# A change to a kernel

A Trainium2 kernel in Tile. Each change is traced through the code before it is run; then its result is given, and at the end why.

## The inputs

From the reference program:

~~~python
D_MODEL = 2048
BATCH = 1
SEQ = 256
DEPTH = 1
HEAD_DIM = 128
A_HEADS = D_MODEL // (2 * HEAD_DIM)
A_WIDTH = A_HEADS * HEAD_DIM
DILATED_PAIRS = ((128, 1), (512, 4), (2048, 16))
BLK = 128
ROPE_THETA = 500000.0
A_ROT_DIM = HEAD_DIM // 4
B_HEADS = D_MODEL // (2 * HEAD_DIM)
MLA_Q_RANK = D_MODEL // 4
MLA_KV_RANK = D_MODEL // 4
MLA_NOPE = 128
MLA_ROPE = 64
MLA_V = 128
B_WIDTH = B_HEADS * MLA_V
MIX_WIDTH = A_WIDTH + B_WIDTH
IN_SPLITS = [A_WIDTH, 2 * A_WIDTH, 3 * A_WIDTH, 3 * A_WIDTH + MLA_Q_RANK,
             3 * A_WIDTH + MLA_Q_RANK + MLA_KV_RANK]
IN_COLS = 3 * A_WIDTH + MLA_Q_RANK + MLA_KV_RANK + MLA_ROPE
PEER_HEADS = 8
PEER_N_KEYS = 128
PEER_N_EXPERTS = PEER_N_KEYS ** 2
PEER_TOPK = 16
PEER_KEY_DIM = 256
PEER_CHUNK = 128
DN_ALPHA = (2 * DEPTH) ** 0.25
DN_BETA = (8 * DEPTH) ** -0.25
kernel_name = 'hybrid_dilated_mla_peer_block'
_first_inputs = setup_inputs
_narrow_inputs = setup_inputs
~~~

The reference program's inputs, by name, type and shape:

~~~text
x: float32 [1, 256, 2048]
c: float32 [1, 2048]
w_ada: float32 [1, 2048, 12288]
b_ada: float32 [1, 12288]
w_in: float32 [1, 2048, 4160]
g_q_lat: float32 [1, 512]
g_kv_lat: float32 [1, 512]
w_uq: float32 [1, 512, 1536]
w_uk: float32 [1, 512, 1024]
w_uv: float32 [1, 512, 1024]
g_out_a: float32 [1, 1024]
g_out_b: float32 [1, 1024]
w_o: float32 [1, 2048, 2048]
ln1_g: float32 [1, 2048]
ln1_b: float32 [1, 2048]
w_pq: float32 [1, 2048, 2048]
sub_key_1: float32 [1, 128, 128]
sub_key_2: float32 [1, 128, 128]
u_table: float32 [1, 16384, 2048]
v_table: float32 [1, 16384, 2048]
ln2_g: float32 [1, 2048]
ln2_b: float32 [1, 2048]
~~~

## The kernel

This version passes the check below. Parts that the changes do not touch are left out, as marked.

~~~python
import itertools
from contextlib import ExitStack
import numpy as np
import concourse.bass as bass
import concourse.tile as tile
from concourse import mybir
from concourse._compat import with_exitstack
F32 = mybir.dt.float32
F32R = mybir.dt.float32r
BF16 = mybir.dt.bfloat16
U32 = mybir.dt.uint32
AF = mybir.ActivationFunctionType
ALU = mybir.AluOpType
AX = mybir.AxisListType
PSUM = bass.MemoryType.PSUM
DRAM = bass.MemoryType.DRAM
P = 128
T = 256
D = 2048
KC = D // P
NKEY = 128
HEADS = 8
TOPK = 16
ALPHA = 2.0 ** 0.25
NEG = -1.0e30
LOWEST = -3.4e38
C_IDENT, C_IOTA = 0, 128
C_COSA, C_SINA, C_COSB, C_SINB = 256, 288, 320, 384
C_NEGA, C_CNT, C_NEGB = 448, 832, 1216
C_END = 1600
V_BADA, V_GQ, V_GKV, V_GOUT = 0, 96, 100, 104
V_C = 120
V_END = 136
F32_PIECES = (4, 3, 2, 3)
PULLS = (2, 1, 1, 3, 0, 1, 1, 1, 3, 1, 0, 1)
PULL_WO = (2, 3, 0, 1, 1, 1, 1, 1, 0, 0, 1, 2)
WO_ORDER = ((0, 2), (0, 3), (1, 2), (1, 3), (1, 1), (0, 0), (1, 0), (0, 1), (2, 0), (2, 1), (2, 2), (2, 3))
IN_ORDER = (
# ... lines 39 to 43 left out
LT_SLOT = (8, 4)
RAW_RING = (0, 1, 2)
PULL_PQ = (4, 4, 0, 0, 2, 0, 0, 5, 6, 0, 2, 0)
Q_FIRST = 2
EARLY = 10.4
LATE = 6
PULL_U = (2.32, 2.23, 1.88, 1.67, 1.83, 2.15, 2.15, 2.41, 2.57, 2.53, 2.28, 2.75, 2.72, 3.19, 2.79, 3.42)
SH1, SC1, G1, SH2, SC2, G2 = 0, 16, 32, 48, 64, 80
@with_exitstack
def tile_hybrid_peer_block(ctx: ExitStack, tc: tile.TileContext, a, out):
    nc = tc.nc
    base = ctx.enter_context(tc.tile_pool(name="base", bufs=1))
    stream = ctx.enter_context(tc.tile_pool(name="stream", bufs=2))
    dram = ctx.enter_context(tc.tile_pool(name="dram", bufs=1, space=DRAM))
    psum = ctx.enter_context(tc.tile_pool(name="psum", bufs=2, space=PSUM))
    def bank(tag, name):
        return psum.tile([P, 512], F32, tag=tag, name=name, bufs=4 if tag == "mm" else 2)
    def banks8(name):
        return [bank(("mm", "mm", "mm", "mm", "tr", "tr", "sm", "sm")[i], f"{name}{i}") for i in range(8)]
    def bcast_row(dst, src_row):
        n = dst.shape[-1]
        nc.sync.dma_start(dst, bass.AP(tensor=src_row.tensor, offset=src_row.offset, ap=[[0, P], [1, n]]))
    def load_piece(src, name, pool=None):
        raw = (pool or stream).tile([P, 4, 512], F32, tag="raw", name=f"raw_{name}", bufs=1 if pool else 3)
        nc.sync.dma_start(raw, src)
        return raw
    ready = {}
    def prepare(src, name):
        ready[name] = piece(src, name)
    def piece(src, name, pool=None):
        if name in ready:
            return ready.pop(name)
        raw = load_piece(src, name, pool)
        parts = []
        for j in range(2):
            hi = stream.tile([P, 2, 512], F32R, tag="hi", name=f"hi_{name}_{j}", bufs=4)
            nc.scalar.copy(hi, raw[:, 2 * j:2 * j + 2, :])
            lo = stream.tile([P, 2, 512], F32R, tag="lo", name=f"lo_{name}_{j}", bufs=4)
            nc.vector.tensor_sub(lo, raw[:, 2 * j:2 * j + 2, :], hi.bitcast(F32))
            parts.append((hi, lo))
        return parts
    def natural_mm(pss, src, k0, name, first, last):
        for j, (hi, lo) in enumerate(piece(src, name)):
            for th in range(2):
                ts = slice(th * P, (th + 1) * P)
                for i in range(2):
                    k = k0 + 2 * j + i
                    mm3(pss[th], act_hi[:, k, ts], act_lo[:, k, ts], hi[:, i, :], lo[:, i, :],
                        start=first and j == 0 and i == 0, stop=last and j == 1 and i == 1)
    def transposed_mm(pss, src, k0, name, first, last):
        for j, (hi, lo) in enumerate(piece(src, name)):
            for e in range(4):
                es = slice(e * P, (e + 1) * P)
                for i in range(2):
                    k = k0 + 2 * j + i
                    mm3(pss[e], hi[:, i, es], lo[:, i, es], act_hi[:, k, :], act_lo[:, k, :],
                        start=first and j == 0 and i == 0, stop=last[e] and j == 1 and i == 1)
    def stacked_mm(pss, src, k0, name, first, last):
        for j, (hi, lo) in enumerate(piece(src, name)):
            hi, lo = (w.rearrange("p a (b n) -> p (a b) n", n=2 * P) for w in (hi, lo))
            for e in range(2):
                es = slice(e * P, (e + 1) * P)
                for i in range(4):
                    k = k0 + 4 * j + i
                    nc.tensor.matmul(pss[e], hi[:, i, es], act[:, k], start=first and j == 0 and i == 0, stop=False)
                    nc.tensor.matmul(pss[e][:, 1], lo[:, i, es], act_hi[:, k, :], start=False,
                                     stop=last and j == 1 and i == 3)
    def mm3(o, sh, sl, mh, ml, start, stop):
        nc.tensor.matmul(o, sh, mh, start=start, stop=False)
        nc.tensor.matmul(o, sh, ml, start=False, stop=False)
        nc.tensor.matmul(o, sl, mh, start=False, stop=stop)
    def natural_f32(pss, src, act, name):
        raw = stream.tile([P, 4, 512], F32, tag="raw", name=f"raw_{name}", bufs=3)
        nc.sync.dma_start(raw, src)
        for th in range(2):
            for i in range(4):
                nc.tensor.matmul(pss[th], act[:, i, th * P:(th + 1) * P], raw[:, i, :], start=i == 0, stop=i == 3)
    def transposed_f32(pss, src, act, name):
        raw = stream.tile([P, 4, 512], F32, tag="raw", name=f"raw_{name}", bufs=3)
        nc.sync.dma_start(raw, src)
        for e in range(4):
            for i in range(4):
                nc.tensor.matmul(pss[e][:, :T], raw[:, i, e * P:(e + 1) * P], act[:, i, :], start=i == 0, stop=i == 3)
    def split(hi, lo, src):
        nc.scalar.copy(hi, src)
        nc.vector.tensor_sub(lo, src, hi.bitcast(F32))
    uid = [0]
    last_rstd = [None]
    def rstd_of(pool, var, n, eps):
        uid[0] += 1
        ve = pool.tile([P, n], F32, tag=f"rs_ve{n}", name=f"rs_ve{uid[0]}", bufs=1)
        nc.vector.tensor_scalar(ve, var, eps, None, op0=ALU.add)
        r = pool.tile([P, n], F32, tag=f"rs_r{n}", name=f"rs_r{uid[0]}", bufs=4)
        nc.scalar.activation(r, ve, AF.Sqrt)
        nc.vector.reciprocal(r, r)
        t = pool.tile([P, n], F32, tag=f"rs_t{n}", name=f"rs_t{uid[0]}", bufs=1)
# ... lines 140 to 144 left out
    def ln_stats(pool, src, eps=1e-5):
        uid[0] += 1
        st = pool.tile([P, 4, 6], F32, tag="ln_st", name=f"ln_st{uid[0]}", bufs=2)
        for i in range(4):
            nc.vector.bn_stats(st[:, i, :], src[:, i * 512:(i + 1) * 512])
        mv = pool.tile([P, 2], F32, tag="ln_mv", name=f"ln_mv{uid[0]}", bufs=2)
        nc.vector.bn_aggr(mv, st)
        return mv, rstd_of(pool, mv[:, 1:2], 1, eps)
    def normalise(dst, src, mv, r):
        nc.vector.tensor_scalar(dst, src, mv[:, 0:1], r, op0=ALU.subtract, op1=ALU.mult)
    ident = base.tile([P, P], F32, name="ident")
    cols = base.tile([P, V_END], F32, name="cols")
    cb = base.tile([P, D], F32, name="cb")
    ones = base.tile([P, P], F32, tag="iota", name="ones")
    nc.vector.memset(ones, 1.0)
    modc = base.tile([P, 96], F32, name="modc")
    modh = base.tile([P, 96], F32, name="modh")
    act = base.tile([P, KC, 2, T], F32R, tag="act", name="act")
    act_hi, act_lo = act[:, :, 0, :], act[:, :, 1, :]
    x1_d = dram.tile([2, P, D], F32, name="x1_d")
    g_d = dram.tile([16, P, NKEY, 16], F32, name="g_d")
    row_d = dram.tile([D], F32, name="row_d")
    def ada(pool, tag, bufs, j):
        w = pool.tile([P, D], F32, tag=tag, name=f"ada{j}", bufs=bufs).rearrange("p (z n) -> p z n", z=2)
        nc.sync.dma_start(w, a["w_ada"][j].rearrange("p (z n) -> p z n", z=2))
        for z in range(2):
            nc.vector.scalar_tensor_tensor(w[:, z, :], w[:, z, :], 1.0, cb[:, z * 1024:(z + 1) * 1024], op0=ALU.mult,
                                           op1=ALU.mult, accum_out=(modc, modh)[z][:, j:j + 1])
    def ada_bias(j0, n):
        one = 1.0 if (SC1 <= j0 < G1 or SC2 <= j0 < G2) else 0.0
        m = modc[:, j0:j0 + n]
        nc.vector.tensor_add(m, m, modh[:, j0:j0 + n])
        nc.vector.scalar_tensor_tensor(m, m, one, cols[:, j0:j0 + n], op0=ALU.add, op1=ALU.add)
    def spread_row(pool, col0, dst):
        ps = bank("sm", "spread")
        nc.tensor.transpose(ps[:16, :P], modc[:, col0:col0 + 16], ident)
        rowt = pool.tile([16, P], F32, name="rowt")
        nc.scalar.copy(rowt, ps[:16, :P])
        nc.sync.dma_start(row_d.rearrange("(c p) -> c p", p=P), rowt)
        bcast_row(dst, row_d)
    def spread_cols(dst, src, name):
        for g in range(4):
            ps = bank("tr", f"{name}_ps{g}")
            for i in range(4):
                dg = stream.tile([P, 2, 512], F32, tag="lo", name=f"{name}_dg{g}_{i}", bufs=4)[:, 0, :P]
                nc.vector.tensor_scalar(dg, ident, src[:, 4 * g + i:4 * g + i + 1], None, op0=ALU.mult)
                nc.tensor.matmul(ps[:, i * P:(i + 1) * P], ones, dg, start=True, stop=True)
            nc.scalar.copy(dst[:, g * 512:(g + 1) * 512], ps)
    def scale_rows(dst, src, r):
        nc.scalar.activation(dst, src, AF.Identity, scale=r)
    with tc.tile_pool(name="front", bufs=1) as front:
        def ada_rest():
            for j in range(G1, SH2):
                ada(front, "ada", 2, j)
                yield
            ada_bias(G1, 16)
            for kg in range(4):
                for i in range(4):
                    for j0 in (SH2, SC2):
                        ada(front, "ada", 2, j0 + 4 * kg + i)
                        yield
                for j0 in (SH2, SC2):
                    ada_bias(j0 + 4 * kg, 4)
        rest = ada_rest()
        def ada_pull(n):
            for _ in range(n):
                next(rest, None)
        pss = {}
        def w_o_piece(step):
            n, kg = WO_ORDER[step]
            order = [k for m, k in WO_ORDER if m == n]
            if kg == order[0]:
                pss[n] = [bank("mm", f"wo_ps{n}_{th}") for th in range(2)]
            natural_mm(pss[n], a["w_o"][n, kg], 4 * kg, f"wo{n}_{kg}", kg == order[0], kg == order[3])
            if 4 <= step < 11:
                n, kg = WO_ORDER[step + 1]
                prepare(a["w_o"][n, kg], f"wo{n}_{kg}")
        with tc.tile_pool(name="mix", bufs=1) as mix, ExitStack() as attn_pool:
            proj = mix.tile([P, 2, 4096], F32, name="proj")
            xnT = mix.tile([P, KC, T], F32, tag="b16", name="xnT")
            xn = []
            nc.sync.dma_start(cols, a["cols"])
            nc.sync.dma_start(ident, a["consts"][:, C_IDENT:C_IDENT + P])
            for th in range(2):
                xt = mix.tile([P, D], F32, tag=f"xt{th}", name=f"xn{th}")
                nc.sync.dma_start(xt, a["x"][th])
                xn.append(xt)
            nc.scalar.activation(cols[:, V_C:V_C + KC], cols[:, V_C:V_C + KC], AF.Silu)
            spread_cols(cb, cols[:, V_C:V_C + KC], "c")
            for th in range(2):
                mv, r = ln_stats(mix, xn[th])
                normalise(xn[th], xn[th], mv, r)
                for g in range(4):
                    ps = bank("tr", f"xnT_ps{th}_{g}")
                    for i in range(4):
                        dc = 4 * g + i
                        nc.tensor.transpose(ps[:, i * P:(i + 1) * P], xn[th][:, dc * P:(dc + 1) * P], ident)
                    nc.scalar.copy(xnT[:, 4 * g:4 * g + 4, th * P:(th + 1) * P], ps.rearrange("p (c t) -> p c t", c=4))
            def modulate(kg, h, kw, half):
                hs = slice(2 * half, 2 * half + 2)
                ks = slice(4 * kg + 2 * half, 4 * kg + 2 * half + 2)
                for j0 in (SH1, SC1):
                    ada_bias(j0 + 4 * kg + 2 * half, 2)
                for i in range(2 * half, 2 * half + 2):
                    dc = 4 * kg + i
                    nc.scalar.activation(h[:, i, :], xnT[:, dc, :], AF.Identity, bias=modc[:, SH1 + dc:SH1 + dc + 1],
                                         scale=modc[:, SC1 + dc:SC1 + dc + 1])
                split(act_hi[:, ks, :], act_lo[:, ks, :], h[:, hs, :])
                for i in range(2 * half, 2 * half + 2):
                    for th in range(2):
                        nc.tensor.matmul(kr_ps[th][:, :64], h[:, i, th * P:(th + 1) * P], kw[:, i, :],
                                         start=(kg == 0 and i == 0), stop=(kg == 3 and i == 3))
            kr_ps = [bank("sm", f"kr_ps{th}") for th in range(2)]
            def w_in_pieces(kg, ns, act):
                pss = [[bank("mm" if z < 2 else "tr", f"win_ps{kg}_{n}_{th}") for th in range(2)]
                       for z, n in enumerate(ns)]
                srcs = []
                for n in ns:
                    if (kg, n) in first:
                        srcs.append(first[kg, n])
                        continue
                    pool = RAW_RING[(8 * kg + n) % len(RAW_RING)] if kg < 3 else 0
                    pool = (None, early_a, early_b)[pool]
                    load = load_piece if n < F32_PIECES[kg] else piece
                    srcs.append(load(a["w_in"][kg, n], f"win{kg}_{n}", pool))
                for half in range(2):
                    for n, ps, src in zip(ns, pss, srcs):
                        for th in range(2):
                            ts = slice(th * P, (th + 1) * P)
                            for i in range(2 * half, 2 * half + 2):
                                if n < F32_PIECES[kg]:
                                    nc.tensor.matmul(ps[th], act[:, i, ts], src[:, i, :], start=i == 0, stop=i == 3)
                                else:
                                    hi, lo = src[half]
                                    k = 4 * kg + i
                                    mm3(ps[th], act_hi[:, k, ts], act_lo[:, k, ts], hi[:, i % 2, :], lo[:, i % 2, :],
                                        start=i == 0, stop=i == 3)
                for n, ps in zip(ns, pss):
                    for th in range(2):
                        dst = proj[:, th, n * 512:(n + 1) * 512]
                        if kg == 0:
                            nc.scalar.copy(dst, ps[th])
                        else:
                            nc.vector.tensor_add(dst, dst, ps[th])
            first = {}
            def ada_in(kg, m):
                j = (SH1, SC1)[m % 2] + 4 * kg + m // 2
                where = (m // 2 % 2) if kg else (0, 2, 1, 0)[m // 2]
                if where == 0:
                    return ada(front, "ada", 2, j)
                if where == 1:
                    return ada(mix, f"xt{m % 2}", 1, j)
                return ada((early_a, early_b)[m % 2], "raw", 1, j)
            def group_start(kg):
                h = mix.tile([P, 4, T], F32, tag="hmod", name=f"hmod{kg}")
                kw = mix.tile([P, 4, 64], F32, tag="kw", name=f"kw{kg}")
                nc.sync.dma_start(kw, a["w_kr"][kg])
                for half in range(2):
                    modulate(kg, h, kw, half)
                return h
            early_pools = ExitStack()
            early_a = early_pools.enter_context(tc.tile_pool(name="early_a", bufs=1))
            early_b = early_pools.enter_context(tc.tile_pool(name="early_b", bufs=1))
            for m in range(4):
                ada_in(0, m)
            for n in range(2):
                first[0, n] = load_piece(a["w_in"][0, n], f"win0_{n}")
            for m in range(4, 8):
                ada_in(0, m)
            for kg in range(3):
                h = group_start(kg)
                m = 0
                for ns in IN_ORDER[kg]:
                    w_in_pieces(kg, ns, h)
                    while m < ns[-1] + 1:
                        ada_in(kg + 1, m)
                        m += 1
            early_pools.close()
            hmod3 = group_start(3)
            attn = attn_pool.enter_context(tc.tile_pool(name="attn", bufs=1))
            cst = mix.tile([P, C_END - C_COSA], F32, name="cst")
            def cc(off, n):
                return cst[:, off - C_COSA:off - C_COSA + n]
            def t384(tag, name):
                return attn.tile([P, 384], F32, tag=tag, name=name, bufs=2)
            def rope(view, nh, half, c_cos, c_sin, name):
                x1 = view[:, :, :, 0:half]
                x2 = view[:, :, :, half:2 * half]
                cos = cc(c_cos, 2 * half).rearrange("p (t f) -> p t f", t=2).unsqueeze(2)
                sin = cc(c_sin, 2 * half).rearrange("p (t f) -> p t f", t=2).unsqueeze(2)
                cos = cos.broadcast_to([P, 2, nh, half])
                sin = sin.broadcast_to([P, 2, nh, half])
                tmp = []
                for j, tag in enumerate(("sm", "e", "pt")):
                    t = t384(tag, f"rope_{name}{j}")
                    tmp.append(t[:, :2 * nh * half].rearrange("p (t h f) -> p t h f", t=2, h=nh))
# ... lines 341 to 346 left out
            def attend(qk_mm, scale, neg, cnt, v, o_cols, name):
# ... lines 348 to 350 left out
                mx = mix.tile([P, 4], F32, tag="mx", name=f"mx_{name}", bufs=2)
# ... lines 352 to 378 left out
            def head_t(src_cols, name, tag):
                ps = bank("tr", f"hT_{name}")
                for i in range(2):
                    for th in range(2):
                        c0 = src_cols + i * P
                        nc.tensor.transpose(ps[:, (2 * i + th) * P:(2 * i + th + 1) * P], proj[:, th, c0:c0 + P], ident)
                t = attn.tile([P, 2, T], F32, tag=tag, name=f"hT_{name}", bufs=2)
                nc.scalar.copy(t, ps.rearrange("p (h t) -> p h t", h=2))
                return t
            def row_norm(c0, n, name):
                ms = mix.tile([P, 2], F32, tag="ms", name=f"ms_{name}", bufs=2)
                for th in range(2):
                    nc.scalar.activation(junk[:, :n], proj[:, th, c0:c0 + n], AF.Square, accum_out=ms[:, th:th + 1])
                nc.vector.tensor_scalar(ms, ms, 1.0 / n, None, op0=ALU.mult)
                r = rstd_of(mix, ms, 2, 1e-6)
                done = last_rstd[0]
                for th in range(2):
                    if n == 1024 and th == 0:
                        nc.vector.tensor_scalar(proj[:, th, c0:c0 + n], proj[:, th, c0:c0 + n], r[:, th:th + 1], None,
                                                op0=ALU.mult)
                    else:
                        scale_rows(proj[:, th, c0:c0 + n], proj[:, th, c0:c0 + n], r[:, th:th + 1])
                return done
            def to_cols(lt, c0, gcol, name):
                for g in range(2):
                    ps = bank("tr", f"{name}_ps{g}")
                    for i in range(2):
                        for th in range(2):
                            c = c0 + (2 * g + i) * P
                            nc.tensor.transpose(ps[:, (2 * i + th) * P:(2 * i + th + 1) * P], proj[:, th, c:c + P],
                                                ident)
                    for i in range(2):
                        c = 2 * g + i
                        nc.scalar.activation(lt[:, c, :], ps[:, 2 * i * P:(2 * i + 2) * P], AF.Identity,
                                             scale=cols[:, gcol + c:gcol + c + 1])
            def to_operand(c0, slot, gcol, name):
                to_cols(lt_kv, c0, gcol, name)
                split(act_hi[:, slot:slot + 4, :], act_lo[:, slot:slot + 4, :], lt_kv)
            def natural(src, act, dst, name):
                pss = [bank("mm", f"{name}_ps{th}") for th in range(2)]
                if name in LAT_F32:
                    natural_f32(pss, src, act, name)
                else:
                    natural_mm(pss, src, LT_SLOT[act is lt_kv], name, True, True)
                for th in range(2):
                    nc.scalar.copy(dst[:, th, :], pss[th])
            def transposed(src, act, dst, name):
                pss = [bank("mm", f"{name}_ps{e}") for e in range(4)]
                if name in LAT_F32:
                    transposed_f32(pss, src, act, name)
                else:
                    transposed_mm([ps[:, :T] for ps in pss], src, LT_SLOT[act is lt_kv], name, True, [True] * 4)
                for e in range(4):
                    nc.scalar.copy(dst[:, e, :], pss[e][:, :T])
            xa = mix.tile([P, D], F32, tag="xt0", name="vb")
            vb = xa.rearrange("p (t n) -> p t n", t=2)
            xb = mix.tile([P, D], F32, tag="xt1", name="qr_lt")
# ... lines 436 to 438 left out
            qk4 = mix.tile([P, KC, T], F32, tag="b16", name="qk4")
            qn, kn, qrT, lt_q = (qk4[:, 4 * j:4 * j + 4, :] for j in range(4))
            def latents():
                w_in_pieces(3, (6, 7), hmod3)
                ada_pull(PULLS[0])
                krd = mix.tile([P, 2, 2, 64], F32, tag="kw", name="krd")
                for th in range(2):
                    nc.scalar.copy(krd[:, th, 0, :], kr_ps[th][:, :64])
                nc.sync.dma_start(cst, a["consts"][:, C_COSA:])
                for n in (0, 2, 4):
                    w_in_pieces(3, (n,), hmod3)
                    ada_pull(PULLS[1])
                rope(krd[:, :, 0:1, :], 1, 32, C_COSB, C_SINB, "kr")
                nc.vector.tensor_copy(krd[:, :, 1, :], krd[:, :, 0, :])
                ps = bank("tr", "krT_ps")
                for th in range(2):
                    nc.tensor.transpose(ps[:, th * P:(th + 1) * P], krd[:, th].rearrange("p j e -> p (j e)"), ident)
                krT = attn.tile([P, T], F32, name="krT")
                nc.scalar.copy(krT, ps[:, :T])
                for c0, gcol, lt, name in ((3072, V_GQ, lt_q, "q"), (3584, V_GKV, lt_kv, "kv")):
                    row_norm(c0, 512, name)
                    to_cols(lt, c0, gcol, f"lt_{name}")
                    slot = LT_SLOT[lt is lt_kv]
                    split(act_hi[:, slot:slot + 4, :], act_lo[:, slot:slot + 4, :], lt)
                return krT
            def heads_a_in(hp):
                return head_t(hp * 256, f"q{hp}", "qT"), head_t(1024 + hp * 256, f"k{hp}", "kT")
            def heads_a(hp, qkT=None):
                qT, kT = qkT or heads_a_in(hp)
                for i in range(2):
                    h = 2 * hp + i
                    def qk(ps):
                        nc.tensor.matmul(ps[:, 0:128], qT[:, i, 0:128], kT[:, i, 0:128], start=True, stop=True)
                        nc.tensor.matmul(ps[:, 128:384], qT[:, i, 128:256], kT[:, i, :], start=True, stop=True)
                    attend(qk, 128.0 ** -0.5, cc(C_NEGA, 384), cc(C_CNT, 384),
                           lambda kb: proj[:, kb, 2048 + h * P:2048 + (h + 1) * P],
                           slice(h * P, (h + 1) * P), f"a{h}")
            def heads_b(h):
                i = h % 4
                def qk(ps):
                    rs = slice(64 * (h % 2), 64 * (h % 2) + 64)
                    nc.tensor.matmul(ps[:, 0:128], qn[:, i, 0:128], kn[:, i, 0:128], start=True, stop=False)
                    nc.tensor.matmul(ps[:, 0:128], qrT[rs, h // 2, 0:128], krT[rs, 0:128], start=False, stop=True)
                    nc.tensor.matmul(ps[:, 128:384], qn[:, i, 128:256], kn[:, i, :], start=True, stop=False)
                    nc.tensor.matmul(ps[:, 128:384], qrT[rs, h // 2, 128:256], krT[rs, :], start=False, stop=True)
                attend(qk, 192.0 ** -0.5, cc(C_NEGB, 384), None, lambda kb: vb[:, kb, h * P:(h + 1) * P],
                       slice(1024 + h * P, 1024 + (h + 1) * P), f"b{h}")
            def rope_a(n):
                rope(proj[:, :, n * 512:(n + 1) * 512].rearrange("p t (h e) -> p t h e", h=4), 4, 16,
                     C_COSA, C_SINA, f"a{n}")
# ... lines 489 to 540 left out
        with tc.tile_pool(name="res", bufs=1) as res:
            r1 = res.tile([P, 2, D], F32, name="r1")
            for th in range(2):
                nc.sync.dma_start(r1[:, th, :], a["x"][th])
            g1b = res.tile([P, D], F32, name="g1b")
            spread_cols(g1b, modc[:, G1:G1 + KC], "g1")
            lng = res.tile([P, D], F32, name="lng")
            lnb = res.tile([P, D], F32, name="lnb")
            st1 = res.tile([P, 2, 4, 6], F32, name="st1")
            st2 = res.tile([P, 2, 4, 6], F32, name="st2")
            def residual(n, th, ps):
                cs = slice(n * 512, (n + 1) * 512)
                tmp = res.tile([P, 512], F32, tag="wo_t", name=f"wo_t{n}_{th}", bufs=2)
                nc.vector.tensor_mul(tmp, ps, g1b[:, cs])
                nc.vector.scalar_tensor_tensor(r1[:, th, cs], r1[:, th, cs], ALPHA, tmp, op0=ALU.mult, op1=ALU.add)
                nc.vector.bn_stats(st1[:, th, n, :], r1[:, th, cs])
# ... lines 557 to 567 left out
            kept = [res.tile([P, 4, 2, 512], F32R, tag=f"kept{j}", name=f"kept{j}") for j in range(2)]
            parts = []
            for kg in range(4):
                raw = stream.tile([P, 4, 512], F32, tag="raw", name=f"raw_wo3_{kg}", bufs=3)
                nc.sync.dma_start(raw, a["w_o"][3, kg])
                for j in range(2):
                    if kg < 2:
                        hi, lo = kept[kg][:, 2 * j], kept[kg][:, 2 * j + 1]
                    else:
                        hi = stream.tile([P, 2, 512], F32R, tag="hi", name=f"hi_wo3_{kg}_{j}", bufs=4)
                        lo = stream.tile([P, 2, 512], F32R, tag="lo", name=f"lo_wo3_{kg}_{j}", bufs=4)
                    split(hi, lo, raw[:, 2 * j:2 * j + 2, :])
                    parts.append((hi, lo))
            def last_columns(th):
                ps = bank("mm", f"wo_ps3_{th}")
                ts = slice(th * P, (th + 1) * P)
                for k in range(KC):
                    hi, lo = parts[k // 2]
                    mm3(ps, act_hi[:, k, ts], act_lo[:, k, ts], hi[:, k % 2, :], lo[:, k % 2, :], start=k == 0,
                        stop=k == KC - 1)
                residual(3, th, ps)
            chain = []
            def norm_of(st, name):
                mv = res.tile([P, 2], F32, tag="mv", name=f"mv_{name}", bufs=4)
                nc.vector.bn_aggr(mv, st)
                r = rstd_of(res, mv[:, 1:2], 1, 1e-5)
                nm = res.tile([P, 1], F32, tag="nm", name=f"nm_{name}", bufs=4)
                chain.append(nc.vector.tensor_scalar(nm, mv[:, 0:1], r, -1.0, op0=ALU.mult, op1=ALU.mult))
                return mv, r, nm
            def affine(th):
                last_columns(th)
                mv, r, _ = norm_of(st1[:, th], f"r1_{th}")
                for n in range(4):
                    xc = r1[:, th, n * 512:(n + 1) * 512]
                    cs = slice(n * 512, (n + 1) * 512)
                    nc.vector.scalar_tensor_tensor(xc, xc, mv[:, 0:1], lng[:, cs], op0=ALU.subtract, op1=ALU.mult)
                    nc.vector.scalar_tensor_tensor(xc, xc, r, lnb[:, cs], op0=ALU.mult, op1=ALU.add)
                    nc.vector.bn_stats(st2[:, th, n, :], xc)
                nc.sync.dma_start(x1_d[th], r1[:, th])
                return norm_of(st2[:, th], f"x1_{th}")
            xT = res.tile([P, KC, T], F32, tag="kept0", name="xT")
            def to_xT(th, r, nm):
                ts = slice(th * P, (th + 1) * P)
                for n in range(4):
                    xc2 = res.tile([P, 512], F32, tag="xc2", name=f"xc2_{th}_{n}", bufs=3)
                    nc.scalar.activation(xc2, r1[:, th, n * 512:(n + 1) * 512], AF.Identity, bias=nm, scale=r)
                    ps = bank("tr", f"h2_ps{th}_{n}")
                    for i in range(4):
                        nc.tensor.transpose(ps[:, i * P:(i + 1) * P], xc2[:, i * P:(i + 1) * P], ident)
                    nc.scalar.copy(xT[:, 4 * n:4 * n + 4, ts], ps.rearrange("p (c t) -> p c t", c=4))
            def to_h2(kg):
                h = res.tile([P, 4, T], F32, tag="h2", name=f"h2_{kg}", bufs=1)
                for i in range(4):
                    dc = 4 * kg + i
                    nc.scalar.activation(h[:, i, :], xT[:, dc, :], AF.Identity, bias=modc[:, SH2 + dc:SH2 + dc + 1],
                                         scale=modc[:, SC2 + dc:SC2 + dc + 1])
                split(act_hi[:, 4 * kg:4 * kg + 4, :], act_lo[:, 4 * kg:4 * kg + 4, :], h)
# ... lines 625 to 630 left out
            with tc.issue_after(chain[3].ins):
                to_xT(1, r, nm)
                zero = res.tile([P, 512], BF16, name="zero")
                nc.vector.memset(zero, 0.0)
                q_ps = banks8("wpq_ps")
                def w_pq_piece(n, kg):
                    transposed_mm([q_ps[2 * n + e // 2][:, e % 2 * T:(e % 2 + 1) * T] for e in range(4)],
                                  a["w_pq"][n, kg], 4 * kg, f"wpq{n}_{kg}", False,
                                  [kg == 3 and e % 2 == 1 for e in range(4)])
# ... lines 640 to 654 left out
    with tc.tile_pool(name="back", bufs=1) as back:
        def w_tile(c, name):
            return back.tile([P, 4, T], F32, tag=f"W{c % 16}", name=name)
        W = [None] * 32
# ... lines 659 to 675 left out
        with tc.tile_pool(name="sel", bufs=1) as sel:
            iota = base.tile([P, P], F32, tag="iota", name="iota")
            nc.sync.dma_start(iota, a["consts"][:, C_IOTA:C_IOTA + P])
            sk = []
            for s in range(2):
                skt = sel.tile([P, P], F32, name=f"sk{s}")
                nc.sync.dma_start(skt, a["sub_keys"][s])
                sk.append(skt)
            i1n = sel.tile([P, T], F32, name="i1n")
            i1T = sel.tile([P, T], F32, name="i1T")
            i2T = sel.tile([P, T], F32, name="i2T")
            gT = sel.tile([P, T], F32, name="gT")
            def top16(src, vals, idxs, n, name):
                tmp = sel.tile([P, 256], F32, tag="mr", name=f"mr_{name}", bufs=1)
                nc.vector.max(vals[:, 0:8], src)
                nc.vector.match_replace(tmp[:, :n], vals[:, 0:8], src, LOWEST)
                nc.vector.max(vals[:, 8:16], tmp[:, :n])
                nc.vector.max_index(idxs[:, 0:8], vals[:, 0:8], src)
                nc.vector.max_index(idxs[:, 8:16], vals[:, 8:16], tmp[:, :n])
            tv = [sel.tile([P, 2, HEADS, TOPK], F32, name=f"tv{th}") for th in range(2)]
            ti = [sel.tile([P, 2, HEADS, TOPK], U32, name=f"ti{th}") for th in range(2)]
            qT = []
            def axis_top(g):
                for th in range(2):
                    ts = slice(th * P, (th + 1) * P)
                    ps = bank("mm", f"sc_ps{th}_{g}")
                    for i in range(4):
                        nc.tensor.matmul(ps[:, i * P:(i + 1) * P], qT[g][:, i, ts], sk[i % 2], start=True, stop=True)
                    s4 = sel.tile([P, 512], F32, tag="s4", name=f"s4_{th}_{g}", bufs=2)
                    nc.scalar.copy(s4, ps)
                    for i in range(4):
                        h, s = 2 * g + i // 2, i % 2
                        top16(s4[:, i * P:(i + 1) * P], tv[th][:, s, h, :], ti[th][:, s, h, :], P, f"{th}_{g}_{i}")
                        yield 1.0
            def pair_top(th):
                ts = slice(th * P, (th + 1) * P)
                v = tv[th]
                fi = sel.tile([P, 2, HEADS, TOPK], F32, tag="fi", name=f"fi{th}")
                nc.vector.tensor_copy(fi, ti[th])
                cv = sel.tile([P, HEADS, TOPK], F32, tag="cv", name=f"cv{th}")
                ci = sel.tile([P, HEADS, TOPK], U32, tag="ci", name=f"ci{th}")
                cand = sel.tile([P, HEADS, 80], F32, tag="cand", name=f"cand{th}")
# ... lines 718 to 727 left out
                res = sel.tile([P, 3, HEADS, TOPK], F32, tag="res", name=f"res{th}")
                pf, over, row, col = [sel.tile([P, HEADS, TOPK], F32, tag=f"pos{j}", name=f"pos{th}_{j}")
                                      for j in range(4)]
                low, shifted, part = [sel.tile([P, HEADS, TOPK], U32, tag=f"au{j}", name=f"au{th}_{j}")
# ... lines 732 to 745 left out
                for s in range(2):
                    af = (row, col)[s]
                    for hh in range(2):
                        hs = slice(4 * hh, 4 * hh + 4)
                        eq = sel.tile([P, NKEY, 16], F32, tag="stg", name=f"eq{th}_{s}_{hh}", bufs=2)
# ... lines 751 to 762 left out
                gs = sel.tile([P, HEADS], F32, tag="gs", name=f"gs{th}")
# ... lines 764 to 774 left out
            def scatter(th, on_vector):
                for tb in range(8 * th, 8 * th + 8):
                    stg = sel.tile([P, NKEY, 16], F32, tag="stg", name=f"stg{tb}", bufs=2)
                    for b in range(4):
                        ps = bank(("sm", "tr")[b % 2], f"g_ps{tb}_{b}")
                        o1 = sel.tile([P, 4, P], F32, tag="o1", name=f"o1_{tb}_{b}", bufs=2)
# ... lines 781 to 789 left out
                        for q in range(4):
                            t = tb * 16 + b * 4 + q
                            o2 = sel.tile([P, P], F32, tag="o2", name=f"o2_{t}", bufs=4)
# ... lines 793 to 797 left out
                    nc.sync.dma_start(g_d[tb], stg)
            def mixed(first, second, ratio):
                spent = [0.0, 0.0]
                gens = [first, second]
                while gens[0] is not None or gens[1] is not None:
                    j = 1 if gens[0] is None or (gens[1] is not None and spent[1] < ratio * spent[0]) else 0
                    c = next(gens[j], None)
                    if c is None:
                        gens[j] = None
                    else:
                        spent[j] += c
                        yield c
            def puller(work):
                left = [0.0]
                def pull(budget):
                    left[0] += budget
                    while left[0] > 0:
                        c = next(work, None)
                        if c is None:
                            return
                        left[0] -= c
                return pull
# ... lines 820 to 837 left out
        with tc.tile_pool(name="val", bufs=1) as val:
            y = val.tile([P, 2, D], F32, name="y")
            gates = [None]
            def v_weights(c):
                if c % 2 == 0:
                    gates[0] = val.tile([P, 16, 8, 16], F32, tag="gl", name=f"gl{c}", bufs=1)
                    nc.sync.dma_start(gates[0], g_d[:, :, 4 * c:4 * c + 8, :].rearrange("b p i t -> p b i t"))
                i0 = c % 2 * 4
                wv = W[c].rearrange("p i (b t) -> p b i t", b=16)
                nc.vector.tensor_mul(wv, wv, gates[0][:, :, i0:i0 + 4, :])
                whi = val.tile([P, 4, T], F32R, tag="whi", name=f"whi{c}", bufs=2)
                wlo = val.tile([P, 4, T], F32R, tag="wlo", name=f"wlo{c}", bufs=2)
                split(whi, wlo, W[c])
                return whi, wlo
            def v_half(half, late):
                pss = banks8(f"v_ps{half}")
                for cl in range(16):
# ... lines 855 to 872 left out
            for c in range(16, 32):
# ... lines 874 to 881 left out
                if c in (26, 28):
                    th = (c - 26) // 2
                    x1 = stream.tile([P, D], F32, tag="raw", name=f"x1_{th}", bufs=3)
# ... lines 885 to 888 left out
            rows = base.tile([P, 2, D], F32, tag="act", name="ln2_rows")
# ... lines 890 to 892 left out
            for i in range(LATE):
                raw = stream.tile([P, 4, 512], F32, tag="raw", name=f"raw_late{i}", bufs=3)
                nc.sync.dma_start(raw, a["v"][P - LATE + i])
                sub = []
                for j in range(2):
                    if i < 4:
                        hi = back.tile([P, 2, 512], F32R, tag=f"W{4 * i + 2 * j}", name=f"hi_late{i}_{j}")
                        lo = back.tile([P, 2, 512], F32R, tag=f"W{4 * i + 2 * j + 1}", name=f"lo_late{i}_{j}")
                    else:
                        hi = stream.tile([P, 2, 512], F32R, tag="hi", name=f"hi_late{i}_{j}", bufs=4)
                        lo = stream.tile([P, 2, 512], F32R, tag="lo", name=f"lo_late{i}_{j}", bufs=4)
# ... lines 904 to 906 left out
            root = val.tile([P, 1], F32, name="root")
            nc.scalar.activation(root, gates[0][:, 0, 0, 0:1], AF.Sqrt)
            for th in range(2):
                ts = slice(th * P, (th + 1) * P)
                yt = y[:, th]
                st = val.tile([P, 4, 6], F32, tag="ln_st", name=f"fin_st{th}", bufs=2)
                for n in range(4):
# ... lines 914 to 921 left out
                    tmp = val.tile([P, 512], F32, tag="fin_t", name=f"fin_t{th}_{n}", bufs=2)
# ... lines 923 to 925 left out
                mv = val.tile([P, 2], F32, tag="ln_mv", name=f"fin_mv{th}", bufs=2)
                nc.vector.bn_aggr(mv, st)
                z = stream.tile([P, 4, 512], F32, tag="raw", name=f"fin_z{th}", bufs=3)
# ... lines 929 to 943 left out
    for half, oc, os in ((16, C_COSA, C_SINA), (32, C_COSB, C_SINB)):
# ... lines 945 to 956 left out
def _layout(i):
    def tiles(w, n):
        k, m = w.shape
        return np.ascontiguousarray(w.reshape(k // 512, 4, P, m // n, n).transpose(0, 3, 2, 1, 4))
    w_in = i["w_in"][0]
    w_uq = i["w_uq"][0].reshape(512, HEADS, 192)
    w_uq = np.concatenate([w_uq[:, :, :128].reshape(512, 1024), w_uq[:, :, 128:].reshape(512, 512)], 1)
    u = i["u_table"][0].reshape(P, 64, 2, 2, 8, P)
    cols = np.concatenate([i["b_ada"][0].reshape(96, P), i["g_q_lat"][0].reshape(4, P), i["g_kv_lat"][0].reshape(4, P),
                           i["g_out_a"][0].reshape(8, P), i["g_out_b"][0].reshape(8, P), i["c"].reshape(KC, P)], 0)
    cont = np.ascontiguousarray
    return {
        "consts": _consts(),
        "cols": cont(cols.T),
        "x": cont(i["x"].reshape(2, P, D)),
        "w_ada": cont(i["w_ada"][0].reshape(D, 96, P).transpose(1, 2, 0)),
        "w_in": tiles(w_in[:, :4096], 512),
        "w_kr": cont(w_in[:, 4096:].reshape(4, 4, P, 64).transpose(0, 2, 1, 3)),
        "w_uq": tiles(w_uq, 512)[0],
        "w_uk": tiles(i["w_uk"][0], 512)[0],
        "w_uv": tiles(i["w_uv"][0], 512)[0],
        "w_o": cont(tiles(i["w_o"][0], 512).transpose(1, 0, 2, 3, 4)),
        "w_pq": cont(tiles(i["w_pq"][0], 512).transpose(1, 0, 2, 3, 4)),
        "ln1_g": cont(i["ln1_g"].reshape(1, D)),
        "ln1_b": cont(i["ln1_b"].reshape(1, D)),
        "ln2_g": cont(i["ln2_g"].reshape(1, D)),
        "ln2_b": cont(i["ln2_b"].reshape(1, D)),
        "sub_keys": cont(np.stack([i["sub_key_1"][0].T, i["sub_key_2"][0].T])),
        "u": cont(u.transpose(1, 3, 5, 4, 2, 0)).reshape(64, 2, P, 4, 512),
        "v": cont(i["v_table"][0].reshape(P, P, D).transpose(1, 0, 2)).reshape(P, P, 4, 512),
    }
def kernel(**inputs):
    import concourse.bacc as _bacc
    from concourse.bass_utils import run_bass_kernel_spmd as _run
    arrays = _layout({k: np.asarray(v) for k, v in inputs.items()})
    nc = _bacc.Bacc("TRN2", target_bir_lowering=False, num_devices=1)
    aps = {k: nc.dram_tensor(f"in_{k}_dram", v.shape, mybir.dt.from_np(v.dtype), kind="ExternalInput").ap()
           for k, v in arrays.items()}
    out = nc.dram_tensor("out_0_dram", (1, T, D), F32, kind="ExternalOutput").ap()
    with tile.TileContext(nc) as tc:
        tile_hybrid_peer_block(tc, aps, out)
    r = _run(nc, [{f"in_{k}_dram": v for k, v in arrays.items()}], core_ids=[0])
    return r.results[0]["out_0_dram"]
~~~

## The check

Each version is built for the chip and then run in the instruction-level simulator with its race detector on. The run must end, and the outputs must be finite and agree with the reference within bounds. A version can fail by a data race, a semaphore race, a deadlock, NaN or inf, wrong values, a read of memory that it has not written, or a refusal by the build. The simulator fills memory that was never written with NaN and refuses most reads of bytes that still belong to an earlier tile. Tile gives a tile its slot at its first write; tiles of one tag take their slots in the order in which the code first writes them, while other ready work may be reordered; a deadlock over slots is found when the kernel is built. The race detector takes semaphore waits and drains, with what follows from them, as order. Queue order serves between TensorE's matmuls and transposes, except in the row-tile case below; on another engine it does not order a compute instruction's write after an earlier compute instruction's read, whatever the distance. It also counts as data races, when nothing orders them, two engines on one PSUM bank and 32-partition quadrant, reads included; two matmuls from different row tiles of one tiling mode into one bank and quadrant; and two Pool instructions in which different Q7 cores both read or both write the same 16 partitions, the cores being counted from each operand's start partition. A wait on an engine's compute instruction covers its earlier compute instructions. Most reads of SBUF or PSUM bytes last written under another tensor's name are refused, padding included.

## Change 1, to the kernel above

~~~diff
--- before.py
+++ after.py
@@ -31,7 +31,7 @@
 V_BADA, V_GQ, V_GKV, V_GOUT = 0, 96, 100, 104
 V_C = 120
 V_END = 136
-F32_PIECES = (4, 3, 2, 3)
+F32_PIECES = (3, 2, 2, 2)
 PULLS = (2, 1, 1, 3, 0, 1, 1, 1, 3, 1, 0, 1)
 PULL_WO = (2, 3, 0, 1, 1, 1, 1, 1, 0, 0, 1, 2)
 WO_ORDER = ((0, 2), (0, 3), (1, 2), (1, 3), (1, 1), (0, 0), (1, 0), (0, 1), (2, 0), (2, 1), (2, 2), (2, 3))
@@ -230,7 +230,57 @@
                 nc.sync.dma_start(xt, a["x"][th])
                 xn.append(xt)
             nc.scalar.activation(cols[:, V_C:V_C + KC], cols[:, V_C:V_C + KC], AF.Silu)
-            spread_cols(cb, cols[:, V_C:V_C + KC], "c")
+            ada_ps = bank("sm", "ada_ps")
+            nc.vector.memset(ada_ps[:, :T], 0.0)
+            strips = mix.tile([P, 2], F32, name="strips")
+            nc.vector.memset(strips, 0.0)
+            for g in range(4):
+                nc.vector.memset(strips[32 * g:32 * g + 1, g // 2:g // 2 + 1], 1.0)
+            early_pools = ExitStack()
+            early_a = early_pools.enter_context(tc.tile_pool(name="early_a", bufs=1))
+            early_b = early_pools.enter_context(tc.tile_pool(name="early_b", bufs=1))
+            def first_load(half):
+                ws = []
+                for k0 in range(0, KC, 8 if half == 0 else 4):
+                    for which in range(2):
+                        if half == 0:
+                            p, tag, bufs = ((front, "ada", 2), (early_a, "raw", 1), (early_b, "raw", 1))[
+                                0 if k0 == 0 else 1 + which]
+                        else:
+                            p, tag, bufs = stream, ("hi", "lo")[which], 4
+                        n = 8 if half == 0 else 4
+                        w = p.tile([P, n, T], F32, tag=tag, name=f"ada0_{half}_{k0}_{which}", bufs=bufs)
+                        nc.sync.dma_start(w, a["w_ada0"][half, which, k0 // 8, :, k0 % 8:k0 % 8 + n])
+                        ws.append((which, k0, w))
+                return ws
+            def first_ada(half, ws):
+                for (_, k0, w0), (_, _, w1) in zip(ws[::2], ws[1::2]):
+                    for i in range(w0.shape[1]):
+                        k = k0 + i
+                        for which, w in enumerate((w0, w1)):
+                            g = 64 * which + 32 * (i % 2)
+                            nc.tensor.matmul(ada_ps[g:g + 1, :T], cols[:, V_C + k:V_C + k + 1], w[:, i, :], start=k < 2,
+                                             stop=k >= KC - 2)
+                if half == 0:
+                    rows = mix.tile([P, 512], F32, tag="hmod", name="ada_rows0")
+                else:
+                    rows = stream.tile([P, 2, 512], F32, tag="lo", name="ada_rows1", bufs=4)[:, 0, :]
+                nc.scalar.copy(rows[:, :T], ada_ps[:, :T])
+                for i in range(2):
+                    nc.tensor.matmul(ada_ps[:, T + 2 * i:T + 2 * i + 2], rows[:, i * P:(i + 1) * P], strips, start=True,
+                                     stop=True)
+                for which, (j0, one) in enumerate(((SH1, 0.0), (SC1, 1.0))):
+                    j = j0 + 2 * half
+                    nc.vector.scalar_tensor_tensor(modc[:, j:j + 2], ada_ps[:, T + which:T + 4:2], one,
+                                                   cols[:, j:j + 2], op0=ALU.add, op1=ALU.add)
+            ws0 = first_load(0)
+            first = {}
+            for n in range(3):
+                first[0, n] = stream.tile([P, 4, 512], F32, tag="raw", name=f"raw_win0_{n}", bufs=3)
+                nc.sync.dma_start(first[0, n][:, 0:2], a["w_in"][0, n, :, 0:2])
+            ws1 = first_load(1)
+            for n in range(3):
+                nc.sync.dma_start(first[0, n][:, 2:4], a["w_in"][0, n, :, 2:4])
             for th in range(2):
                 mv, r = ln_stats(mix, xn[th])
                 normalise(xn[th], xn[th], mv, r)
@@ -240,21 +290,26 @@
                         dc = 4 * g + i
                         nc.tensor.transpose(ps[:, i * P:(i + 1) * P], xn[th][:, dc * P:(dc + 1) * P], ident)
                     nc.scalar.copy(xnT[:, 4 * g:4 * g + 4, th * P:(th + 1) * P], ps.rearrange("p (c t) -> p c t", c=4))
+            first_ada(0, ws0)
             def modulate(kg, h, kw, half):
                 hs = slice(2 * half, 2 * half + 2)
                 ks = slice(4 * kg + 2 * half, 4 * kg + 2 * half + 2)
+                if kg == 0 and half == 1:
+                    first_ada(1, ws1)
                 for j0 in (SH1, SC1):
-                    ada_bias(j0 + 4 * kg + 2 * half, 2)
+                    if kg > 0:
+                        ada_bias(j0 + 4 * kg + 2 * half, 2)
                 for i in range(2 * half, 2 * half + 2):
                     dc = 4 * kg + i
                     nc.scalar.activation(h[:, i, :], xnT[:, dc, :], AF.Identity, bias=modc[:, SH1 + dc:SH1 + dc + 1],
                                          scale=modc[:, SC1 + dc:SC1 + dc + 1])
                 split(act_hi[:, ks, :], act_lo[:, ks, :], h[:, hs, :])
-                for i in range(2 * half, 2 * half + 2):
-                    for th in range(2):
-                        nc.tensor.matmul(kr_ps[th][:, :64], h[:, i, th * P:(th + 1) * P], kw[:, i, :],
-                                         start=(kg == 0 and i == 0), stop=(kg == 3 and i == 3))
-            kr_ps = [bank("sm", f"kr_ps{th}") for th in range(2)]
+            def rotary_keys(kg, h, kw):
+                for i in range(4):
+                    g = 64 * (i % 2)
+                    nc.tensor.matmul(kr_ps[g:g + 64, :T], kw[:, i, :], h[:, i, :], start=(kg == 0 and i < 2),
+                                     stop=(kg == 3 and i >= 2))
+            kr_ps = bank("sm", "kr_ps")
             def w_in_pieces(kg, ns, act):
                 pss = [[bank("mm" if z < 2 else "tr", f"win_ps{kg}_{n}_{th}") for th in range(2)]
                        for z, n in enumerate(ns)]
@@ -286,41 +341,33 @@
                             nc.scalar.copy(dst, ps[th])
                         else:
                             nc.vector.tensor_add(dst, dst, ps[th])
-            first = {}
             def ada_in(kg, m):
                 j = (SH1, SC1)[m % 2] + 4 * kg + m // 2
-                where = (m // 2 % 2) if kg else (0, 2, 1, 0)[m // 2]
-                if where == 0:
+                if m // 2 % 2 == 0:
                     return ada(front, "ada", 2, j)
-                if where == 1:
-                    return ada(mix, f"xt{m % 2}", 1, j)
-                return ada((early_a, early_b)[m % 2], "raw", 1, j)
+                return ada(mix, f"xt{m % 2}", 1, j)
             def group_start(kg):
                 h = mix.tile([P, 4, T], F32, tag="hmod", name=f"hmod{kg}")
                 kw = mix.tile([P, 4, 64], F32, tag="kw", name=f"kw{kg}")
                 nc.sync.dma_start(kw, a["w_kr"][kg])
                 for half in range(2):
                     modulate(kg, h, kw, half)
-                return h
-            early_pools = ExitStack()
-            early_a = early_pools.enter_context(tc.tile_pool(name="early_a", bufs=1))
-            early_b = early_pools.enter_context(tc.tile_pool(name="early_b", bufs=1))
-            for m in range(4):
-                ada_in(0, m)
-            for n in range(2):
-                first[0, n] = load_piece(a["w_in"][0, n], f"win0_{n}")
-            for m in range(4, 8):
-                ada_in(0, m)
+                    if kg == 0 and half == 0:
+                        spread_cols(cb, cols[:, V_C:V_C + KC], "c")
+                return h, kw
             for kg in range(3):
-                h = group_start(kg)
+                h, kw = group_start(kg)
                 m = 0
                 for ns in IN_ORDER[kg]:
                     w_in_pieces(kg, ns, h)
+                    if ns[0] == 0:
+                        rotary_keys(kg, h, kw)
                     while m < ns[-1] + 1:
                         ada_in(kg + 1, m)
                         m += 1
             early_pools.close()
-            hmod3 = group_start(3)
+            hmod3, kw = group_start(3)
+            rotary_keys(3, hmod3, kw)
             attn = attn_pool.enter_context(tc.tile_pool(name="attn", bufs=1))
             cst = mix.tile([P, C_END - C_COSA], F32, name="cst")
             def cc(off, n):
@@ -442,8 +489,14 @@
                 w_in_pieces(3, (6, 7), hmod3)
                 ada_pull(PULLS[0])
                 krd = mix.tile([P, 2, 2, 64], F32, tag="kw", name="krd")
+                krT = attn.tile([P, T], F32, name="krT")
+                nc.scalar.copy(krT, kr_ps[:, :T])
+                both = attn.tile([P, 64], F32, name="both")
+                nc.vector.tensor_add(both, ident[:, 0:64], ident[:, 64:128])
                 for th in range(2):
-                    nc.scalar.copy(krd[:, th, 0, :], kr_ps[th][:, :64])
+                    nc.tensor.matmul(kr_ps[:, 256 + th * 64:320 + th * 64], krT[:, th * P:(th + 1) * P], both, start=True,
+                                     stop=True)
+                    nc.scalar.copy(krd[:, th, 0, :], kr_ps[:, 256 + th * 64:320 + th * 64])
                 nc.sync.dma_start(cst, a["consts"][:, C_COSA:])
                 for n in (0, 2, 4):
                     w_in_pieces(3, (n,), hmod3)
@@ -453,7 +506,6 @@
                 ps = bank("tr", "krT_ps")
                 for th in range(2):
                     nc.tensor.transpose(ps[:, th * P:(th + 1) * P], krd[:, th].rearrange("p j e -> p (j e)"), ident)
-                krT = attn.tile([P, T], F32, name="krT")
                 nc.scalar.copy(krT, ps[:, :T])
                 for c0, gcol, lt, name in ((3072, V_GQ, lt_q, "q"), (3584, V_GKV, lt_kv, "kv")):
                     row_norm(c0, 512, name)
@@ -970,6 +1022,8 @@
         "cols": cont(cols.T),
         "x": cont(i["x"].reshape(2, P, D)),
         "w_ada": cont(i["w_ada"][0].reshape(D, 96, P).transpose(1, 2, 0)),
+        "w_ada0": cont(i["w_ada"][0][:, :4096].reshape(2, 8, P, 2, 2048)[..., :512].reshape(2, 8, P, 2, 2, 256)
+                       .transpose(4, 3, 0, 2, 1, 5)),
         "w_in": tiles(w_in[:, :4096], 512),
         "w_kr": cont(w_in[:, 4096:].reshape(4, 4, P, 64).transpose(0, 2, 1, 3)),
         "w_uq": tiles(w_uq, 512)[0],
~~~

### Trace

1. Hunks in order.
- `F32_PIECES`: pieces (0,3), (1,2), (3,2) move from the plain path to the hi/lo path.
- Setup: `ada_ps` (tag sm), `strips`, early pools opened sooner, `first_load`/`first_ada`, three `first` raw tiles filled in two DMAs.
- `modulate`: kg 0 takes its columns from `first_ada`; `rotary_keys` replaces the inner matmuls; `kr_ps` becomes one bank.
- `ada_in` loses its third place; `group_start` gains `spread_cols` and returns `kw`.
- `latents`: `krT` is written earlier, `both` is new, and the key transpose goes through `kr_ps[:, 256:384]`.
- `_layout`: `w_ada0`.

2. Layout of `w_ada0`. `[:, :4096]` reshaped to (2, 8, 128, 2, 2048) gives k group, k in group, p, which, column. `[..., :512]` cut as (2, 256) gives the halves. The transpose (4,3,0,2,1,5) gives half, which, group, p, 8, 256. `a["w_ada0"][half, which, k0 // 8, :, k0 % 8:k0 % 8 + n]` is [128, n, 256]. For half 1, k0=12: group 1, entries 4 to 7, so k = 12 to 15. This agrees with `cols[:, V_C + k]`, since c is reshaped to (KC, P) and transposed.

3. Accumulation in `ada_ps`. k=0 writes partitions 0 and 64, k=1 writes 32 and 96, each with `start=k < 2`. The last are k=14 and k=15. Does one start clear another open group? The Trainium skill's PSUM page says the clear covers the bank and only the quadrants written; M=1 writes one quadrant. The four groups lie in four quadrants, so none loses its bits. K is 128 throughout, hence one row tile and different column tiles; start partitions 0/32/64/96 are legal.

4. Is the copy `rows[:, :T] <- ada_ps[:, :T]` reading unwritten partitions? `nc.vector.memset(ada_ps[:, :T], 0.0)` wrote all 128 in fp32, and matmuls overwrite only the four named rows; inactive partitions keep their data. In half 1 the rows start afresh and the others remain zero. Every byte read is finite.

5. Collapse. `strips[32g, g // 2]` is 1: rows 0 and 32 go to column 0, rows 64 and 96 to column 1. Output columns are T+2i+which. `T + which:T + 4:2` reads 256, 258 or 257, 259, matching j and j+1. The second `start=True` clears bits, not the first's data. The add uses one PSUM input and `cols[:, j:j+2]`, with 1.0 for SC1. `modc` columns 0 to 3 and 16 to 19 are thus complete, and `ada_bias` is skipped there, so the unwritten `modh` columns are never read.

6. Slots of lo. `ws1` takes k0 = 0, 4, 8, 12: four hi and four lo tiles, filling both tags. Then `spread_cols` is traced after half 0 and asks for sixteen lo tiles, before `first_ada(1, ws1)`, which reads `ws1`, is traced. Does this lock? The first `dg` waits for the release of lo tile k0=0, whose readers are later in the code. Those matmuls need the `ws1` DMAs, `cols`, and the end of half 0's reads of `ada_ps`; none needs `cb` or a `dg`. Being ready work, they may be placed ahead, and release lo tiles one by one. The order of first writes within lo is ws1, dg, `ada_rows1`: `ada_rows1` needs earlier `dg` tiles released, and these need only a tr bank, whose earlier users are the transposes of `xn`. The wait graph has no cycle. The remaining dependence is on the scheduler really moving the matmuls forward, which the check's description permits.

7. Other slots. Raw has three slots, all held by `first`. A further stream raw tile, such as piece 3 (ring index 0), waits for the matmuls of an earlier `first` piece; those need `h`, their own DMA and their PSUM banks. IN_ORDER is left out; any order in which a later piece's load waits on an independent `first` piece stays acyclic. `first[0, n]` for n=0..2 needs n < `F32_PIECES[0]` = 3, and it holds. hi/lo under three split pieces: the fifth hi tile waits on the first's half-0 matmuls, which do not depend on it.
`ws0` uses front ada twice and early_a/early_b raw once each, 8 KiB as before; the next loads into those slots wait on `first_ada(0)`. `ada_rows0` (2 KiB) in hmod is read before `hmod0` is first written.

8. Split pieces read `act_hi`/`act_lo` at k = 4·kg + i. `modulate` fills those for every kg before `w_in_pieces`. Piece (3,2) reads k=12..15 in the loop `for n in (0, 2, 4)`, ahead of the latent splits into slots 8 and 4. The values stay.

9. Rotary keys. `kr_ps[g:g + 64, :T]`, g = 0 for even i and 64 for odd; K=128, M=64. Starts at kg 0, i=0 and 1; stops at kg 3, i=2 and 3. The two groups lie in disjoint quadrants. `rotary_keys` runs when `ns[0] == 0`; whether each IN_ORDER[kg] has exactly one such entry is left out. The `while m < ns[-1] + 1` loop and the preloading of pieces 0 and up suggest it, without settling it. The call precedes the next `group_start`, so `h` and `kw` are still that group's; `krd` takes tag kw after `rotary_keys(3, ...)`.

10. `latents`. `krT` copies both halves; `both[p, e]` is 1 where p mod 64 = e, so the product krT^T·both adds the halves and gives [token, 64], the former `krd[:, th, 0, :]`. The starts clear bits after `krT` was copied out. PE writing th=1 beside the scalar read of th=0 shares a bank; the dependency tracking serialises same-bank pairs of two engines within one tensor. `krT` is later overwritten from `ps`, after both matmuls read it: an ordinary tracked write after read. `both` is 256 bytes a partition and `strips` is tiny, so space hardly grows. `both` has two SBUF inputs starting in quadrant 0.

11. Time of `cb`: its first reader is `ada_in(1, 0)`, after `group_start(0)` has traced `spread_cols`. `ada_rest` is pulled later still. The removed `ada_in(0, m)` had no other reader.

12. Weighing: no certain fault appears. The riskiest new access is `spread_cols` asking for lo slots held by `ws1`; it closes because `first_ada(1, ws1)` depends on nothing that `spread_cols` produces. The hidden IN_ORDER leaves a small doubt over `ns[0] == 0`. The forecast is a pass.

Verdict before the run: it passes the check (chance of passing: 79 in 100).

### Result

The version passed the check. It also gave the right result on a Trainium2 chip.

## Why change 1 passed

A near version deadlocked:

~~~text
DeadlockException: Deadlock detected!
Tile ada_rows1_359 (needed by I-360, InstTensorCopy from kernel.py::263) is waiting for a slot of tag 'hmod' of pool 'mix' (bufs=1); all of that tag's slots are held by hmod0_264.
Tile raw_win0_3_425 (needed by I-426, InstDMACopy from kernel.py::68) is waiting for a slot of tag 'raw' of pool 'stream' (bufs=3); all of that tag's slots are held by raw_win0_0_114, raw_win0_1_116, raw_win0_2_118.
Tile raw_win0_7_593 (needed by I-594, InstDMACopy from kernel.py::68) is waiting for a slot of tag 'raw' of pool 'early_a' (bufs=1); all of that tag's slots are held by raw_win0_4_467.
[cut]
~~~

From that version to this one (the hunks that bear on the fault; one other is left out):

~~~diff
--- before.py
+++ after.py
@@ -255,16 +255,22 @@
                 return ws
             def first_ada(half, ws):
-                for which, k0, w in ws:
-                    for i in range(w.shape[1]):
-                        k, g = k0 + i, 32 * (i % 4)
-                        nc.tensor.matmul(ada_ps[g:g + 1, which * T:(which + 1) * T], cols[:, V_C + k:V_C + k + 1], w[:, i, :],
-                                         start=k < 4, stop=k >= KC - 4)
-                rows = mix.tile([P, 512], F32, tag="hmod", name=f"ada_rows{half}")
-                nc.scalar.copy(rows, ada_ps)
-                for i in range(4):
-                    nc.tensor.matmul(ada_ps[:, 2 * i:2 * i + 2], rows[:, i * P:(i + 1) * P], strips, start=True, stop=True)
+                for (_, k0, w0), (_, _, w1) in zip(ws[::2], ws[1::2]):
+                    for i in range(w0.shape[1]):
+                        k = k0 + i
+                        for which, w in enumerate((w0, w1)):
+                            g = 64 * which + 32 * (i % 2)
+                            nc.tensor.matmul(ada_ps[g:g + 1, :T], cols[:, V_C + k:V_C + k + 1], w[:, i, :], start=k < 2,
+                                             stop=k >= KC - 2)
+                if half == 0:
+                    rows = mix.tile([P, 512], F32, tag="hmod", name="ada_rows0")
+                else:
+                    rows = stream.tile([P, 2, 512], F32, tag="lo", name="ada_rows1", bufs=4)[:, 0, :]
+                nc.scalar.copy(rows[:, :T], ada_ps[:, :T])
+                for i in range(2):
+                    nc.tensor.matmul(ada_ps[:, T + 2 * i:T + 2 * i + 2], rows[:, i * P:(i + 1) * P], strips, start=True,
+                                     stop=True)
                 for which, (j0, one) in enumerate(((SH1, 0.0), (SC1, 1.0))):
                     j = j0 + 2 * half
-                    nc.vector.scalar_tensor_tensor(modc[:, j:j + 2], ada_ps[:, 4 * which:4 * which + 4:2], one,
+                    nc.vector.scalar_tensor_tensor(modc[:, j:j + 2], ada_ps[:, T + which:T + 4:2], one,
                                                    cols[:, j:j + 2], op0=ALU.add, op1=ALU.add)
             ws0 = first_load(0)
~~~

The easiest place to break is the slot for the half-1 rows in `first_ada`. `group_start(0)` allocates `hmod0` in tag `hmod` of `mix` (one slot). `modulate` writes its first two chunks in half 0, and its last two only after `first_ada(1, ws1)` has filled `modc` columns 2, 3, 18 and 19.

The near version put those rows at `mix.tile([P, 512], F32, tag="hmod", name=f"ada_rows{half}")`. The message names the pair: `ada_rows1_359` waits for the slot held by `hmod0_264`. From the code, `hmod0` cannot finish without those rows, so the cycle closes. The raw waits on `raw_win0_0` to `raw_win0_2` are likely consequences, since those pieces multiply with `hmod0`; so, likely, is the one on `raw_win0_4`.

Here the line `rows = stream.tile([P, 2, 512], F32, tag="lo", name="ada_rows1", bufs=4)[:, 0, :]` keeps it right. Earlier `lo` tiles are the four of `ws1` and the sixteen `dg`; none needs `hmod0` complete. `ada_rows0` may stay in `hmod`, because its readers finish before `hmod0` is first written.

Likely, and not run: the near version also opened both `which` groups in one bank and quadrant, where by the PSUM page the later start clears the other's bits. `g = 64 * which + 32 * (i % 2)` separates them.

The trace in hindsight. The forecast was right. Step 6 decided it: `ada_rows1` in `lo` follows `ws1` and `dg`, with no cycle; step 7 places `ada_rows0` before `hmod0`. The half-1 `hmod` cycle itself was not spelled out.

Step 12 is too wide: "`first_ada(1, ws1)` depends on nothing that `spread_cols` produces". Only its matmuls on `ws1` are free of it; the copy into `ada_rows1`, which the `strips` matmuls then read, needs a `lo` slot after sixteen `dg` tiles, as step 6 says.

Step 6's reliance on the scheduler moving matmuls forward was a guess; the passing build settles it. Step 9 rested on the left-out IN_ORDER; the right result settles that too, in the simulator and separately on the chip.

To carry over. When a change puts a scratch tile in a one-slot tag shared with a longer-lived tile, check whether that tile is written in parts and whether a later part needs the scratch.
